# A change to a kernel

A Trainium2 kernel in Tile. Each change is traced through the code before it is run; then its result is given, and at the end why.

## The inputs

From the reference program:

~~~python
D_MODEL = 1024
BATCH = 1
SEQ = 1024
DEPTH = 1
MLA_HEADS = 8
MLA_Q_LORA = 384
MLA_KV_LORA = 256
MLA_NOPE = 64
MLA_ROPE = 32
MLA_V = 64
MLA_W = MLA_HEADS * MLA_V
ROPE_THETA = 10000.0
Q_BLOCK = 128
MLSTM_HEADS = 4
MLSTM_DH = 128
MLSTM_W = MLSTM_HEADS * MLSTM_DH
MLSTM_CHUNK = 64
CONV_WIDTH = 5
D_FF = 4 * D_MODEL
NORM_EPS = 1e-6
IN_SPLITS = (MLA_Q_LORA, MLA_KV_LORA, MLA_ROPE, MLSTM_W, MLSTM_W, MLSTM_W, MLSTM_W, 4 * MLSTM_HEADS, D_MODEL, D_MODEL)
IN_COLS = MLA_Q_LORA + MLA_KV_LORA + MLA_ROPE + 4 * MLSTM_W + 4 * MLSTM_HEADS + 2 * D_MODEL
kernel_name = "hybrid_mla_mlstm_gated_block"
_drawn_inputs = setup_inputs
def setup_inputs(seed: int = 0) -> dict:
    key = jax.random.key(seed)
    ks = jax.random.split(key, 24)
    def nrm(k, shape, fan_in):
        return jax.random.normal(k, shape, jnp.float32) * (fan_in ** -0.5)
    def gain(k, shape):
        return 1.0 + 0.02 * jax.random.normal(k, shape, jnp.float32)
    x = jax.random.normal(ks[0], (BATCH, SEQ, D_MODEL), jnp.float32)
    offset = jax.random.randint(ks[1], (BATCH, 1), 0, 1024, dtype=jnp.int32)
    positions = jnp.arange(SEQ, dtype=jnp.int32)[None, :] + offset
    fgate_base = jnp.linspace(3.0, 6.0, MLSTM_HEADS, dtype=jnp.float32)
    return {
        "x": x,
        "positions": positions,
        "norm_mix_g": gain(ks[2], (DEPTH, D_MODEL)),
        "w_in": nrm(ks[3], (DEPTH, D_MODEL, IN_COLS), D_MODEL),
        "mla_q_norm_g": gain(ks[4], (DEPTH, MLA_Q_LORA)),
        "mla_w_uq": nrm(ks[5], (DEPTH, MLA_Q_LORA, MLA_HEADS * (MLA_NOPE + MLA_ROPE)), MLA_Q_LORA),
        "mla_kv_norm_g": gain(ks[6], (DEPTH, MLA_KV_LORA)),
        "mla_w_ukv": nrm(ks[7], (DEPTH, MLA_KV_LORA, MLA_HEADS * (MLA_NOPE + MLA_V)), MLA_KV_LORA),
        "mlstm_conv_w": nrm(ks[8], (DEPTH, CONV_WIDTH, 1, 2 * MLSTM_W), CONV_WIDTH),
        "mlstm_conv_b": 0.02 * jax.random.normal(ks[9], (DEPTH, 2 * MLSTM_W), jnp.float32),
        "mlstm_igate_b": 0.1 * jax.random.normal(ks[10], (DEPTH, 2, MLSTM_HEADS), jnp.float32),
        "mlstm_fgate_b": fgate_base + 0.1 * jax.random.normal(ks[11], (DEPTH, 2, MLSTM_HEADS), jnp.float32),
        "mlstm_out_norm_g": gain(ks[12], (DEPTH, MLSTM_W)),
        "w_branch_mla": nrm(ks[13], (DEPTH, MLA_W, D_MODEL), MLA_W),
        "w_branch_mlstm": nrm(ks[14], (DEPTH, MLSTM_W, D_MODEL), MLSTM_W),
        "w_out": nrm(ks[15], (DEPTH, D_MODEL, D_MODEL), D_MODEL),
        "norm_mlp_g": gain(ks[16], (DEPTH, D_MODEL)),
        "w_mlp_up": nrm(ks[17], (DEPTH, D_MODEL, D_FF), D_MODEL),
        "w_mlp_down": nrm(ks[18], (DEPTH, D_FF, D_MODEL), D_FF),
        "norm_final_g": gain(ks[19], (D_MODEL,)),
    }
def setup_inputs(seed=0):
    import zlib
    import numpy as np
    out = dict(_drawn_inputs(seed))
    spreads = {}
    factors = {'norm_mix_g': 5.039,
     'mla_q_norm_g': 8.0,
     'mla_kv_norm_g': 8.0,
     'mlstm_conv_b': 64.0,
     'mlstm_igate_b': 64.0,
     'mlstm_out_norm_g': 37.321,
     'norm_mlp_g': 8.96,
     'norm_final_g': 8.171}
    for name, (base, spread) in spreads.items():
        noise = np.random.default_rng([zlib.crc32(name.encode()), seed]).standard_normal(out[name].shape)
        drawn = base * np.exp(spread * noise) if base else spread * noise
        out[name] = __import__('jax').numpy.asarray(drawn.astype(out[name].dtype))
    for name, factor in factors.items():
        out[name] = (out[name] * factor).astype(out[name].dtype)
    return out
~~~

## The kernel

This version passes the check below. Parts that the changes do not touch are left out, as marked.

~~~python
import math
from contextlib import ExitStack
import numpy as np
import concourse.bass as bass
import concourse.tile as tile
from concourse import mybir
from concourse.masks import make_identity
from concourse._compat import with_exitstack
F32 = mybir.dt.float32
F32R = mybir.dt.float32r
I32 = mybir.dt.int32
AF = mybir.ActivationFunctionType
ALU = mybir.AluOpType
AX = mybir.AxisListType
PSUM = bass.MemoryType.PSUM
P = 128
S = 1024
D = 1024
NT = S // P
KT = D // P
EPS = 1e-6
QL, KVL, ROPE, NOPE, VD = 384, 256, 32, 64, 64
MH = 8
LH, DH = 4, 128
DFF = 4096
IN_COLS = 4784
OFF_CQ, OFF_CKV, OFF_MQ, OFF_MK, OFF_MV, OFF_MO, OFF_MG, OFF_GA, OFF_GB = (
    0, 384, 672, 1184, 1696, 2208, 2720, 2736, 3760)
SCALE = (NOPE + ROPE) ** -0.5
CSC = 0.25 * DH ** -0.5
NEG = -1.0e30
VW = DH + 2
@with_exitstack
def kernel_body(ctx: ExitStack, tc: tile.TileContext, x, positions, norm_mix_g, w_in, mla_q_norm_g,
# ... lines 35 to 39 left out
    const = ctx.enter_context(tc.tile_pool(name="const", bufs=1))
    sm = ctx.enter_context(tc.tile_pool(name="small", bufs=4))
    sl = ctx.enter_context(tc.tile_pool(name="slots", bufs=NSLOT))
    wp = ctx.enter_context(tc.tile_pool(name="wp", bufs=NWR))
    dr = ctx.enter_context(tc.tile_pool(name="dr", bufs=16, space=bass.MemoryType.DRAM))
    psa = ctx.enter_context(tc.tile_pool(name="psa", bufs=2, space=PSUM))
    psb = ctx.enter_context(tc.tile_pool(name="psb", bufs=4, space=PSUM))
    ctx.enter_context(nc.allow_non_contiguous_dma(reason="weight column blocks"))
    cnt = [0]
    def nm(p):
        cnt[0] += 1
        return f"{p}{cnt[0]}"
    def slot(shape, dt=F32, p="s"):
        return sl.tile(shape, dt, tag="s", name=nm(p))
    def small(shape, dt=F32, tag="m", bufs=4):
        return sm.tile(shape, dt, tag=tag, name=nm("m"), bufs=bufs)
    def bankA(p="a"):
        return psa.tile([P, 1024], F32, tag="A", name=nm(p))
    def bankB(p="b"):
        return psb.tile([P, 512], F32, tag="B", name=nm(p))
    def dump(name, ap, dst):
        if name in dbg:
            nc.sync.dma_start(out=dst(dbg[name]), in_=ap)
    def split(h, l, src, scale=None, eng=None):
        if scale is None:
            nc.scalar.copy(out=h, in_=src)
            (eng or nc.vector).tensor_tensor(out=l, in0=src, in1=h.bitcast(F32), op=ALU.subtract)
        else:
            nc.scalar.activation(out=h, in_=src, func=AF.Copy, scale=scale)
            nc.vector.scalar_tensor_tensor(out=l, in0=src, scalar=scale, in1=h.bitcast(F32),
                                           op0=ALU.mult, op1=ALU.subtract)
    class Stream:
        def __init__(self, ahead=2, eng=None):
            self.eng = eng or nc.vector
            self.plan, self.where, self.done, self.pos, self.ahead = [], {}, {}, 0, ahead
            self.raw = []
        def add(self, key, w, cols, K):
            N = sum(n for _, n in cols)
            per = max(1, 1024 // N)
            for k0 in range(0, K // P, per):
                kn = min(per, K // P - k0)
                self.plan.append((key, [w[k0 * P:(k0 + kn) * P, c:c + n] for c, n in cols], kn, N))
            self.where[key] = len(self.plan)
        def load(self, upto):
            for i in range(self.pos + len(self.raw), min(len(self.plan), upto)):
                ky, segs, kn, N = self.plan[i]
                raw = wp.tile([P, kn, N], F32, tag="wr", name=nm("wr"))
                o = 0
                for ap in segs:
                    n = ap.shape[-1]
                    nc.sync.dma_start(out=raw[:, :, o:o + n], in_=ap.rearrange("(k p) n -> p k n", p=P))
                    o += n
                self.raw.append(raw)
        def fetch(self, upto):
            while self.pos < min(len(self.plan), upto):
                self.load(self.pos + 1)
                raw = self.raw.pop(0)
                ky, segs, kn, N = self.plan[self.pos]
                self.pos += 1
                h = slot([P, kn, N], F32R, "wh")
                l = slot([P, kn, N], F32R, "wl")
                split(h, l, raw, eng=self.eng)
                self.done.setdefault(ky, []).extend((h[:, k, :], l[:, k, :]) for k in range(kn))
        def get(self, key):
            self.fetch(self.where[key] + self.ahead)
            return self.done.pop(key)
    def urgent(g, off):
        while True:
            with tc.high_priority(offset=off):
                try:
                    c = next(g)
                except StopIteration:
                    return
            yield c
    def woven(*gs):
        gs = [[g, float(tot), 0.0] for g, tot in gs]
        while gs:
            e = min(gs, key=lambda e: e[2] / e[1])
            try:
                c = next(e[0])
                e[2] += c
                yield c
            except StopIteration:
                gs.remove(e)
    clock, later_on = [0.0], []
    def defer(delay, fn):
        later_on.append((clock[0] + delay, fn))
        later_on.sort(key=lambda e: e[0])
    def settle(upto=None):
        while later_on and (upto is None or later_on[0][0] <= upto):
            later_on.pop(0)[1]()
    def weave(*gs):
        for c in woven(*gs):
            clock[0] += c
            settle(clock[0])
    def seq(*gs):
        for g in gs:
            yield from g
    class Tr:
        def __init__(self, kt):
            self.kt = kt
            self.h = [[None] * ((kt + 1) // 2) for _ in range(2)]
            self.l = [[None] * ((kt + 1) // 2) for _ in range(2)]
        def alloc(self, half, j):
            if 2 * j + 1 < self.kt:
                self.h[half][j] = slot([P, 2, 512], F32R, "th")
                self.l[half][j] = slot([P, 2, 512], F32R, "tl")
            elif half == 0:
                h, l = slot([P, 2, 512], F32R, "th"), slot([P, 2, 512], F32R, "tl")
                for i in range(2):
                    self.h[i][j], self.l[i][j] = h[:, i:i + 1, :], l[:, i:i + 1, :]
        def whole(self, half, k):
            return self.h[half][k // 2][:, k % 2, :], self.l[half][k // 2][:, k % 2, :]
        def tile(self, t, k):
            c = slice((t % 4) * P, (t % 4 + 1) * P)
            h, l = self.whole(t // 4, k)
            return h[:, c], l[:, c]
    def nat_mm(ps, tr, t, wts, extra=()):
        n = len(wts)
        for k in range(n):
            xh, xl = tr.tile(t, k)
            wh, wl = wts[k]
            nc.tensor.matmul(out=ps, lhsT=xh, rhs=wh, start=(k == 0), stop=False)
            nc.tensor.matmul(out=ps, lhsT=xh, rhs=wl, start=False, stop=False)
            nc.tensor.matmul(out=ps, lhsT=xl, rhs=wh, start=False, stop=(k == n - 1))
    def tr_mm_halves(ps, tr, wts):
        n = tr.kt
        for half in range(2):
            o = ps[:, half * 512:(half + 1) * 512]
            for k in range(n):
                xh, xl = tr.whole(half, k)
                nc.tensor.matmul(out=o, lhsT=wts[k][0], rhs=xh, start=(k == 0), stop=False)
                nc.tensor.matmul(out=o, lhsT=wts[k][0], rhs=xl, start=False, stop=False)
                nc.tensor.matmul(out=o, lhsT=wts[k][1], rhs=xh, start=False, stop=(k == n - 1))
                yield 0.65
    def tr_mm(ps, tr, wts):
        n = tr.kt
        for k in range(n):
            for half in range(2):
                xh, xl = tr.whole(half, k)
                o = ps[:, half * 512:(half + 1) * 512]
                nc.tensor.matmul(out=o, lhsT=wts[k][0], rhs=xh, start=(k == 0), stop=False)
                nc.tensor.matmul(out=o, lhsT=wts[k][0], rhs=xl, start=False, stop=False)
            for half in range(2):
                xh, _ = tr.whole(half, k)
                o = ps[:, half * 512:(half + 1) * 512]
                nc.tensor.matmul(out=o, lhsT=wts[k][1], rhs=xh, start=False, stop=(k == n - 1))
            yield 1.3
    wi = w_in[0]
    HD = NOPE + ROPE
    GROUPS = ((0, 1, 2), (3, 4, 5), (6, 7))
    FC = 2
    w_ml, w_ga, w_la, w_at, w_mg, w_ff = Stream(2), Stream(1), Stream(3), Stream(0), Stream(), Stream()
    for h in range(LH):
        cols = [(OFF_MV + h * DH, DH), (OFF_MO + h * DH, DH)]
        if h == 0:
            w_ml.add(("vo", h), wi, cols + [(OFF_MG, 16)], D)
        for i, off in enumerate((OFF_MQ, OFF_MK)):
            w_ml.add(("qk", h, i), wi, [(off + h * DH, DH)], D)
        if h > 0:
            w_ml.add(("vo", h), wi, cols, D)
    for m in range(8):
        w_ga.add(("ga", m), wi, [(OFF_GA + m * P, P)], D)
    for m in range(8):
        w_ga.add(("gb", m), wi, [(OFF_GB + m * P, P)], D)
        w_ga.add(("wb", m), w_branch_mlstm[0], [(m * P, P)], LH * DH)
    w_la.add("cq", wi, [(OFF_CQ, QL)], D)
    w_la.add("ckv", wi, [(OFF_CKV, KVL + ROPE)], D)
    for hs in GROUPS:
        w_at.add(("uq", hs[0]), mla_w_uq[0], [(hs[0] * HD, len(hs) * HD)], QL)
        w_at.add(("ukv", hs[0]), mla_w_ukv[0], [(hs[0] * P, len(hs) * P)], KVL)
    for m in range(8):
        w_mg.add(("wa", m), w_branch_mla[0], [(m * P, P)], MH * VD)
    for n in range(2):
        w_mg.add(("wo", n), w_out[0], [(n * 512, 512)], D)
    NF = DFF // P
    order = [("up", 0)]
    for f0 in range(0, NF, FC):
        order += [("up", f) for f in range(f0 + 1, min(f0 + FC + 1, NF))] + [("dn", f) for f in range(f0, f0 + FC)]
    for kind, f in order:
        if kind == "up":
            w_ff.add((kind, f), w_mlp_up[0], [(f * P, P)], D)
        else:
            w_ff.add((kind, f), w_mlp_down[0][f * P:(f + 1) * P], [(0, D)], P)
    xt = [slot([P, 1024], F32, "x") for _ in range(8)]
    def load_x(*ts):
        for t in ts:
            nc.sync.dma_start(out=xt[t], in_=x[0, t * P:(t + 1) * P, :])
    boot = slot([P, 1024], F32, "boot")
    nc.scalar.dma_start(out=boot[0:8, 0:P], in_=norm_mix_g[0].rearrange("(k p) -> k p", p=P))
    load_x(0, 1)
    nc.scalar.dma_start(out=boot[0:8, P:2 * P].bitcast(I32), in_=positions[0].rearrange("(c p) -> c p", p=P))
    w_ml.load(1)
    load_x(2, 3)
    w_ml.load(3)
    load_x(4, 5, 6, 7)
    stage = boot[0:80, 0:P]
    pos_i, pos_f = boot[0:8, P:2 * P].bitcast(I32), boot[0:8, 2 * P:3 * P]
    tri = [boot[:, (3 + d) * P:(4 + d) * P] for d in range(2)]
    gates = boot[:, 5 * P:6 * P].rearrange("p (i d c h) -> p i d c h", i=2, d=2, c=8)
    rr = boot[:, 6 * P:6 * P + 64]
    ident = boot[:, 7 * P:8 * P]
    make_identity(nc, ident)
    identr = const.tile([P, P], F32R, name="identr")
    nc.vector.tensor_copy(out=identr, in_=ident)
    ident = identr.bitcast(F32)
    ones_c = const.tile([P, 1], F32, name="ones_c")
    nc.vector.memset(ones_c, 1.0)
    negm = []
    for d in range(2):
        t = tri[d]
        nc.gpsimd.memset(t, 1.0)
        sgn = 1 if d == 0 else -1
        nc.gpsimd.affine_select(out=t, in_=t, pattern=[[sgn, P]], compare_op=ALU.is_ge, fill=0.0, base=0,
                                channel_multiplier=-sgn)
        r = const.tile([P, P], F32R, name=f"neg{d}")
        nc.vector.tensor_scalar(out=r, in0=t, scalar1=-NEG, scalar2=NEG, op0=ALU.mult, op1=ALU.add)
        negm.append(r)
    mhalf = const.tile([P, 4], F32, name="mhalf")
    nc.gpsimd.memset(mhalf, -0.5)
    def rstd(mean, n):
        t = small([P, 4], tag="rs0")
        nc.gpsimd.tensor_scalar(out=t[:, :n], in0=mean, scalar1=EPS, scalar2=1.0, op0=ALU.add, op1=ALU.mult)
        r = small([P, 4], tag="rs1")
        nc.gpsimd.tensor_tensor(out=r[:, :n], in0=t[:, :n], in1=mhalf[:, :n], op=ALU.pow)
        return r
    vec_rows = [("gmix", norm_mix_g, 8), ("gq", mla_q_norm_g, 3), ("gkv", mla_kv_norm_g, 2),
                ("cb", mlstm_conv_b, 8), ("go", mlstm_out_norm_g, 4), ("gmlp", norm_mlp_g, 8)]
    vo, r0 = {}, 0
    for n, ap, k in vec_rows:
        vo[n] = r0
        r0 += k
    vo["cw"] = r0
    r0 += 40
    bias_bc = const.tile([P, 2, 2, 4], F32, name="bias_bc")
    pv = bankB()
    nc.tensor.transpose(out=pv[:, 0:8], in_=stage[0:8], identity=ident[0:8, 0:8])
    vmix = const.tile([P, 8], F32, name="vmix")
    nc.vector.tensor_copy(out=vmix, in_=pv[:, 0:8])
    vecs = const.tile([P, 80], F32, name="vecs")
    def load_vecs():
        for n, ap, k in vec_rows[1:]:
            nc.sync.dma_start(out=stage[vo[n]:vo[n] + k, :], in_=ap[0].rearrange("(k p) -> k p", p=P))
        nc.sync.dma_start(out=stage[vo["cw"]:r0, :], in_=mlstm_conv_w[0, :, 0, :].rearrange("j (m p) -> (j m) p", p=P))
        nc.sync.dma_start(out=bias_bc[:, 0], in_=mlstm_igate_b.broadcast_to([P, 2, 4]))
        nc.sync.dma_start(out=bias_bc[:, 1], in_=mlstm_fgate_b.broadcast_to([P, 2, 4]))
    def late_vecs():
        pv = bankB()
        nc.tensor.transpose(out=pv[:, 0:r0], in_=stage[0:r0], identity=ident[0:r0, 0:r0])
        nc.vector.tensor_copy(out=vecs[:, 0:r0], in_=pv[:, 0:r0])
        nc.vector.tensor_scalar(out=vecs[:, vo["go"]:vo["go"] + 4], in0=vecs[:, vo["go"]:vo["go"] + 4], scalar1=0.5,
                                scalar2=None, op0=ALU.mult)
    def vec(n, i):
        return vecs[:, vo[n] + i:vo[n] + i + 1]
    xT = Tr(8)
    def norm_x(t):
        ms = small([P, 4], tag="ms")
        jk = slot([P, 1024], F32, "j")
        nc.scalar.activation(out=jk, in_=xt[t], func=AF.Square, scale=1.0 / 32.0, accum_out=ms[:, 0:1])
        r = rstd(ms[:, 0:1], 1)
        if t == 0:
            nc.vector.tensor_scalar(out=xt[t], in0=xt[t], scalar1=r[:, 0:1], scalar2=None, op0=ALU.mult)
        else:
            nc.gpsimd.tensor_scalar(out=xt[t], in0=xt[t], scalar1=r[:, 0:1], scalar2=1.0, op0=ALU.mult, op1=ALU.mult)
    def transpose_x(q):
        half, c = q // 2, slice((q % 2) * 256, (q % 2) * 256 + 256)
        for k2 in range(4):
            if q % 2 == 0:
                xT.alloc(half, k2)
            pb = bankB()
            for i in range(2):
                for j in range(2):
                    nc.tensor.transpose(out=pb[:, (i * 2 + j) * P:(i * 2 + j + 1) * P],
                                        in_=xt[q * 2 + j][:, (k2 * 2 + i) * P:(k2 * 2 + i + 1) * P], identity=ident)
            for i in range(2):
                h, l = xT.whole(half, k2 * 2 + i)
                split(h[:, c], l[:, c], pb[:, i * 256:(i + 1) * 256], vmix[:, k2 * 2 + i:k2 * 2 + i + 1])
    norm_x(0)
    norm_x(1)
    load_vecs()
    w_ml.fetch(1)
    norm_x(2)
    norm_x(3)
    transpose_x(0)
    w_ml.fetch(3)
    transpose_x(1)
    for t in range(4, 8):
        norm_x(t)
    w_ml.fetch(w_ml.where["vo", 0] + 1)
    posT = const.tile([P, 8], F32, name="posT")
    def positions_in():
        nc.gpsimd.tensor_copy(out=pos_f, in_=pos_i)
        pp = bankB()
        nc.tensor.transpose(out=pp[:, 0:8], in_=pos_f, identity=ident[0:8, 0:8])
        nc.vector.tensor_copy(out=posT, in_=pp[:, 0:8])
    rot = {}
    def rotary():
# ... lines 337 to 345 left out
        for w in range(2):
            nc.vector.tensor_tensor(out=ang[:, w], in0=posT.unsqueeze(2).broadcast_to([P, 8, 16]),
                                    in1=invt.unsqueeze(1).broadcast_to([P, 8, 16]), op=ALU.mult)
            nc.vector.tensor_scalar(out=cyc[:, w], in0=ang[:, w], scalar1=float(np.float32(1 / (2 * math.pi))),
                                    scalar2=0.25 if w == 0 else 0.0, op0=ALU.mult, op1=ALU.add)
        nc.vector.tensor_scalar(out=cyc, in0=cyc, scalar1=12582912.0, scalar2=None, op0=ALU.add)
        nc.vector.tensor_scalar(out=cyc, in0=cyc, scalar1=12582912.0, scalar2=None, op0=ALU.subtract)
        c1 = 6.28125
        c2 = float(np.float32(math.ldexp(round(math.ldexp(2 * math.pi - c1, 20)), -20)))
        c3 = float(np.float32(2 * math.pi - c1 - c2))
        for cc in (c1, c2, c3):
            nc.vector.scalar_tensor_tensor(out=ang, in0=cyc, scalar=-cc, in1=ang, op0=ALU.mult, op1=ALU.add)
        nc.vector.tensor_scalar(out=ang[:, 0], in0=ang[:, 0], scalar1=math.pi / 2, scalar2=None, op0=ALU.add)
        nc.vector.tensor_scalar(out=ang, in0=ang, scalar1=-3.1415925, scalar2=3.1415925, op0=ALU.max, op1=ALU.min)
        nc.scalar.activation(out=cs, in_=ang, func=AF.Sin)
        dump("cs", cs, lambda o: o)
        cos2, sin2 = [tab[:, w * 256:(w + 1) * 256].rearrange("p (t a i) -> p t a i", t=8, a=2) for w in range(2)]
        nc.vector.tensor_copy(out=cos2, in_=cs[:, 0].unsqueeze(2).broadcast_to([P, 8, 2, 16]))
        nc.vector.tensor_scalar(out=sin2[:, :, 0, :], in0=cs[:, 1], scalar1=-1.0, scalar2=None, op0=ALU.mult)
        nc.vector.tensor_copy(out=sin2[:, :, 1, :], in_=cs[:, 1])
        rot.update(cos=cos2, sin=sin2, k=tab[:, 512:768].rearrange("p (t d) -> p t d", t=8))
    G = {}
    def gt(n, shape=(P, 64), dt=F32):
        return const.tile(list(shape), dt, name="g_" + n)
    def gs(gtmp):
        i = [0]
        def take(shape=(P, 64), dt=F32):
            n = int(np.prod(shape[1:]))
            ap = gtmp[0:shape[0], i[0]:i[0] + n]
            i[0] += n
            if len(shape) == 3:
                ap = ap.rearrange("p (a b) -> p a b", a=shape[1])
            return ap
        return take
    def v4(ap):
        return ap.rearrange("p (d c h) -> p d c h", d=2, c=8)
# ... lines 382 to 429 left out
        gmx, bl, cmn = gb[:, 0], gb[:, 1], gb[:, 2]
# ... lines 431 to 471 left out
    def mlstm_in(h):
        v, th, qk = {}, {}, []
        def vo():
            wt = w_ml.get(("vo", h))
            N = 2 * DH + (16 if h == 0 else 0)
# ... lines 477 to 501 left out
        def conv():
            for i in range(2):
# ... lines 504 to 512 left out
                for j in (0, 1, 3, 4):
                    o = j - 2
                    a, b = max(0, -o), min(S, S - o)
                    nc.vector.scalar_tensor_tensor(out=acc[:, a:b], in0=raw[:, a + o:b + o],
                                                   scalar=vec("cw", j * 8 + m), in1=acc[:, a:b], op0=ALU.mult,
                                                   op1=ALU.add)
                def silu(raw=raw, acc=acc):
                    nc.scalar.activation(out=raw, in_=acc, func=AF.Tanh, scale=0.5)
                    nc.vector.scalar_tensor_tensor(out=acc, in0=raw, scalar=1.0, in1=acc, op0=ALU.add, op1=ALU.mult)
                    defer(DCONV[1], parts)
                def parts(acc=acc):
                    hh = slot([P, 1024], F32R, "qh")
                    ll = slot([P, 1024], F32R, "ql")
                    split(hh, ll, acc)
                    qk.append((acc, hh, ll))
# ... lines 528 to 531 left out
    def mlstm_core(h):
        settle()
        v, th, ((_, qh, ql), (k2, kh, kl)) = inp.pop(h)
# ... lines 535 to 565 left out
        W = [None, None]
# ... lines 567 to 584 left out
        def st(c, d):
            return cst[c // 4][:, c % 4, d, :]
# ... lines 587 to 640 left out
        def squares(q, nd):
            ms = small([P, 4], tag="ms")
            for c in range(4):
                nc.scalar.activation(out=nd[:, c, 0, 0:DH], in_=y[:, q * 4 + c, :], func=AF.Square, scale=DH ** -0.5,
                                     accum_out=ms[:, c:c + 1])
            r = rstd(ms[:, 0:4], 4)
            defer(DY[2], lambda: gate(q, r))
        def gate(q, r):
            for c in range(4):
                cc = q * 4 + c
                nc.vector.scalar_tensor_tensor(out=y[:, cc, :], in0=y[:, cc, :], scalar=r[:, c:c + 1],
                                               in1=th[:, cc, :], op0=ALU.mult, op1=ALU.mult)
# ... lines 653 to 682 left out
    def flip_y():
        settle()
        for h in range(LH):
            for q in range(2):
                if h % 2 == 0:
                    yT_tr.alloc(q, h // 2)
                pb = bankB()
                for c in range(4):
                    nc.tensor.transpose(out=pb[:, c * P:(c + 1) * P], in_=ynat[h][:, q * 4 + c, :], identity=ident)
                a, b = yT_tr.whole(q, h)
                split(a, b, pb, vec("go", h))
                yield 0.45
    siga, brb = [], []
    def gate_a(ms):
        for m in ms:
            wt = w_ga.get(("ga", m))
            pa = bankA()
            yield from tr_mm(pa, xT, wt)
            s = slot([P, 1024], F32, "sg")
            nc.scalar.activation(out=s, in_=pa, func=AF.Tanh, scale=0.5)
            nc.vector.tensor_scalar(out=s, in0=s, scalar1=0.5, scalar2=0.5, op0=ALU.mult, op1=ALU.add)
            dt_ = dr.tile([P, 1024], F32, tag="siga", name=nm("da"), bufs=8)
            nc.sync.dma_start(out=dt_, in_=s)
            siga.append(dt_)
    def gate_b():
        for m in range(8):
# ... lines 709 to 720 left out
            dt_ = dr.tile([P, 1024], F32, tag="brb", name=nm("db"), bufs=8)
# ... lines 722 to 724 left out
    up = {}
    cq, ckv = Tr(3), Tr(2)
    def rope(dst, src, t, hn, eng):
        s4 = src.rearrange("p h (a i) -> p h a i", a=2)
        d4 = dst.rearrange("p h (a i) -> p h a i", a=2)
        tmp = small([P, 3, 2, 16], tag="rp", bufs=2)[:, 0:hn]
        sin, cos = (rot[n][:, t].unsqueeze(1).broadcast_to([P, hn, 2, 16]) for n in ("sin", "cos"))
        eng.tensor_tensor(out=tmp, in0=s4[:, :, ::-1, :], in1=sin, op=ALU.mult)
        eng.tensor_tensor(out=d4, in0=s4, in1=cos, op=ALU.mult)
        eng.tensor_tensor(out=d4, in0=d4, in1=tmp, op=ALU.add)
    def latents():
        def flip(tr, kn, g, half, cn):
            for k in range(kn):
                if k % 2 == 0:
                    tr.alloc(half, k // 2)
                pb = bankB()
                for j in range(4):
                    nc.tensor.transpose(out=pb[:, j * P:(j + 1) * P], in_=cn[j // 2][:, j % 2, k * P:(k + 1) * P],
                                        identity=ident)
                h_, l_ = tr.whole(half, k)
                split(h_, l_, pb, vec(g, k))
                yield 0.45
# ... lines 747 to 777 left out
    TIN, TCORE, TMM = 42.0, 14.5, 10.4
# ... lines 779 to 790 left out
    def up_flip(half, qs, QK):
        for i in range(len(QK)):
            for w in range(2):
                pb = bankB()
                for j in range(4):
                    nc.tensor.transpose(out=pb[0:HD, j * P:(j + 1) * P], in_=qs[j][:, w, i, :], identity=ident)
                tt = slot([P, 2, 512], F32R, "qkT")
                split(tt[0:HD, 0], tt[0:HD, 1], pb[0:HD, :], SCALE if w == 0 else None)
                QK[i][w].append(tt)
                yield 0.45
    def up_first(heads):
        hn, h0 = len(heads), heads[0]
        wq, wkv = w_at.get(("uq", h0)), w_at.get(("ukv", h0))
        per = 1024 // (hn * P)
        per = 4 if per >= 4 else 2
        VV = [slot([P, per, hn, 2, VD], F32R, "vv") for _ in range(8 // per)]
        QK = [[[], []] for _ in heads]
        for half in range(2):
            qs = []
            for j in range(4):
                t = half * 4 + j
                pa = bankA()
                nat_mm(pa[:, 0:hn * HD], cq, t, wq)
                nat_mm(pa[:, 512:512 + hn * P], ckv, t, wkv)
                pq = pa[:, 0:hn * HD].rearrange("p (h d) -> p h d", h=hn)
                pk = pa[:, 512:512 + hn * P].rearrange("p (h d) -> p h d", h=hn)
                qk_ = slot([P, 2, hn, HD], F32, "qk")
                nc.scalar.copy(out=qk_[:, 0], in_=pq)
                nc.scalar.copy(out=qk_[:, 1, :, 0:NOPE], in_=pk[:, :, 0:NOPE])
                rope(qk_[:, 0, :, NOPE:HD], qk_[:, 0, :, NOPE:HD], t, hn, nc.gpsimd)
                nc.gpsimd.tensor_copy(out=qk_[:, 1, :, NOPE:HD],
                                      in_=rot["k"][:, t:t + 1, :].broadcast_to([P, hn, ROPE]))
                vt = VV[t // per][:, t % per]
                split(vt[:, :, 0, :], vt[:, :, 1, :], pk[:, :, NOPE:P])
                qs.append(qk_)
                yield 2.1
                if h0 == 0 and t == 1:
                    yield from up.pop("last flip")
            if half == 0:
                if h0 == 0:
                    q0 = qs
                else:
                    yield from up_flip(0, qs, QK)
            elif h0 == 0:
                yield from up_flip(0, q0, QK)
        up[h0] = (VV, QK, qs)
    def up_second(heads):
        VV, QK, qs = up.pop(heads[0])
        for i, hd in enumerate(heads):
            qkv[hd] = (QK[i][0], QK[i][1], [v[:, j, i] for v in VV for j in range(v.shape[1])])
        yield from up_flip(1, qs, QK)
    probs = {}
    def scores(hd, q):
        Q, K, _ = qkv[hd]
        probs[hd, q] = []
        for j in range(2):
            t = (q * 2 + j) % 4
            qt = Q[q // 2][0:HD, :, t * P:(t + 1) * P]
            pa = bankA()
            for kk in range(2):
                o = pa[:, kk * 512:(kk + 1) * 512]
                kt_ = K[kk][0:HD]
                nc.tensor.matmul(out=o, lhsT=qt[:, 0], rhs=kt_[:, 0], start=True, stop=False)
                nc.tensor.matmul(out=o, lhsT=qt[:, 0], rhs=kt_[:, 1], start=False, stop=False)
                nc.tensor.matmul(out=o, lhsT=qt[:, 1], rhs=kt_[:, 0], start=False, stop=True)
            with tc.high_priority(offset=HP):
                st_ = small([P, 4], tag="st", bufs=12)
                nc.vector.tensor_reduce(out=st_[:, 0:1], in_=pa, axis=AX.X, op=ALU.max, negate=True)
                pn = slot([P, 1024], F32, "P")
                nc.scalar.activation(out=pn, in_=pa, func=AF.Exp, bias=st_[:, 0:1], accum_out=st_[:, 1:2])
            nc.vector.reciprocal(out=st_[:, 2:3], in_=st_[:, 1:2])
            nc.gpsimd.tensor_scalar(out=pn, in0=pn, scalar1=st_[:, 2:3], scalar2=1.0, op0=ALU.mult, op1=ALU.mult)
            probs[hd, q].append(pn)
            yield 1.3
    steps, pts, av = [], {}, {}
    def flip_p(step):
        hd, q, k2 = step
        Pn = probs[hd, q]
        pb = bankB()
        for k in range(2):
            for j in range(2):
                nc.tensor.transpose(out=pb[:, (k * 2 + j) * P:(k * 2 + j + 1) * P],
                                    in_=Pn[j][:, (k2 * 2 + k) * P:(k2 * 2 + k + 1) * P], identity=ident)
        pt = slot([P, 2, 512], F32R, "pt")
        split(pt[:, 0], pt[:, 1], pb)
        pts[step] = pt
    def apply_v(step):
        hd, q, k2 = step
        VV = qkv[hd][2]
        if k2 == 0:
            av[0] = bankB("av")
        po = av[0]
        pt = pts.pop(step)
        for k in range(2):
            kt = k2 * 2 + k
# ... lines 886 to 889 left out
        if k2 == 3:
            lo, hi = (slice(0, 64), slice(64, 128)) if hd % 2 == 0 else (slice(64, 128), slice(0, 64))
            yo = yA[hd // 2][lo, q * 256:(q + 1) * 256]
            nc.scalar.copy(out=yo, in_=po[hi, 0:256])
            nc.vector.tensor_tensor(out=yo, in0=po[lo, 0:256], in1=yo, op=ALU.add)
    LAG, FLAG = 2, 4
    pend = []
    def values():
        hd, q = pend.pop(0)
        for k2 in range(4):
            steps.append((hd, q, k2))
            flip_p(steps[-1])
            yield 0.44
            if len(steps) > FLAG:
                apply_v(steps.pop(0))
                yield 0.43
    def attend(hd):
        for q in range(4):
            if len(pend) < LAG:
                yield from scores(hd, q)
            else:
                yield from woven((scores(hd, q), 2.6), (values(), 3.5))
            pend.append((hd, q))
    for n, heads in enumerate(GROUPS):
        if n == 0:
            weave((up_first(heads), 1.0))
            rest = up_second(heads)
            next(rest)
            next(rest)
            weave((attend(0), 21.0), (rest, 8.0))
        for hd in heads[1 if n == 0 else 0:-1]:
            if hd == heads[-2] and n + 1 < len(GROUPS):
                w_at.fetch(2 * n + 4)
            weave((attend(hd), 1.0))
        if n + 1 < len(GROUPS):
            weave((attend(heads[-1]), 24.4), (up_first(GROUPS[n + 1]), 19.5))
            weave((values(), 3.5), (up_second(GROUPS[n + 1]), 2.7))
        else:
            w_mg.fetch(1)
            weave((attend(heads[-1]), 1.0))
    w_mg.fetch(2)
    while pend:
        weave((values(), 1.0))
    while steps:
        apply_v(steps.pop(0))
    for m in range(4):
        dump("y_attn", yA[m], lambda o, m=m: o[m])
    yAt = Tr(4)
    for half in range(2):
        for k in range(4):
            if k % 2 == 0:
                yAt.alloc(half, k // 2)
            a, b = yAt.whole(half, k)
            split(a, b, yA[k][:, half * 512:(half + 1) * 512])
    mg = Tr(8)
    for m in range(8):
        if m % 2 == 0:
            for half in range(2):
                mg.alloc(half, m // 2)
        wt = w_mg.get(("wa", m))
        sa = slot([P, 1024], F32, "sa")
        nc.sync.dma_start(out=sa, in_=siga[m])
        sb = slot([P, 1024], F32, "sb")
        nc.sync.dma_start(out=sb, in_=brb[m])
        pa = bankA()
        weave(((tr_mm_halves if m == 0 else tr_mm)(pa, yAt, wt), 1.0))
        nc.vector.tensor_tensor(out=sa, in0=pa, in1=sa, op=ALU.mult)
        nc.vector.tensor_tensor(out=sa, in0=sa, in1=sb, op=ALU.add)
        for half in range(2):
            a, b = mg.whole(half, m)
            split(a, b, sa[:, half * 512:(half + 1) * 512])
    wo = [w_mg.get(("wo", n)) for n in range(2)]
    w_ff.fetch(1)
    x2T = Tr(8)
    xm = []
    for half in range(2):
        xn = []
        ms = small([P, 4], tag="ms")
        for j in range(4):
            t = half * 4 + j
            xx = slot([P, 1024], F32, "xm")
            nc.sync.dma_start(out=xx, in_=x[0, t * P:(t + 1) * P, :])
            pa = bankA()
            for n in range(2):
                nat_mm(pa[:, n * 512:(n + 1) * 512], mg, t, wo[n])
            nc.vector.tensor_tensor(out=xx, in0=pa, in1=xx, op=ALU.add)
            dump("xmid", xx, lambda o, t=t: o[t])
            y = slot([P, 1024], F32, "xn")
            nc.scalar.activation(out=y, in_=xx, func=AF.Square, scale=1.0 / 32.0, accum_out=ms[:, j:j + 1])
            r = rstd(ms[:, j:j + 1], 1)
            nc.vector.tensor_scalar(out=y, in0=xx, scalar1=r[:, 0:1], scalar2=None, op0=ALU.mult)
            xm.append(xx)
            xn.append(y)
        for k in range(8):
            if k % 2 == 0:
                x2T.alloc(half, k // 2)
            pb = bankB()
            for j in range(4):
                nc.tensor.transpose(out=pb[:, j * P:(j + 1) * P], in_=xn[j][:, k * P:(k + 1) * P], identity=ident)
            h_, l_ = x2T.whole(half, k)
            split(h_, l_, pb, vec("gmlp", k))
    hidden = {}
    def up(f):
        pa = bankA()
        weave(((tr_mm_halves if f == 0 else tr_mm)(pa, x2T, w_ff.get(("up", f))), 1.0))
        r = slot([P, 1024], F32, "u")
        nc.scalar.activation(out=r, in_=pa, func=AF.Relu)
        nc.vector.tensor_tensor(out=r, in0=pa, in1=r, op=ALU.mult)
        a, b = slot([P, 1024], F32R, "hh"), slot([P, 1024], F32R, "hl")
        split(a, b, r)
        hidden[f] = (a, b)
    up(0)
    for f0 in range(0, NF, FC):
        for f in range(f0 + 1, min(f0 + FC + 1, NF)):
            up(f)
        hid = [hidden.pop(f) for f in range(f0, f0 + FC)]
        wd = [w_ff.get(("dn", f))[0] for f in range(f0, f0 + FC)]
        last = f0 + FC == NF
        if last:
            gf = slot([P, 1024], F32, "gf")
            nc.sync.dma_start(out=gf, in_=norm_final_g.unsqueeze(0).broadcast_to([P, 1024]))
        def down(t, i, pos):
            a, b = hid[i]
            wh, wl = wd[i]
            ts_ = slice(t * P, (t + 1) * P)
            for n in range(2):
                c = slice(n * 512, (n + 1) * 512)
                nc.tensor.matmul(out=pos[n], lhsT=a[:, ts_], rhs=wh[:, c], start=(i == 0), stop=False)
                nc.tensor.matmul(out=pos[n], lhsT=a[:, ts_], rhs=wl[:, c], start=False, stop=False)
            for n in range(2):
                c = slice(n * 512, (n + 1) * 512)
                nc.tensor.matmul(out=pos[n], lhsT=b[:, ts_], rhs=wh[:, c], start=False, stop=(i == FC - 1))
        def finish(t, pos):
            with tc.high_priority(offset=HPM):
                for n in range(2):
                    c = slice(n * 512, (n + 1) * 512)
                    nc.vector.tensor_tensor(out=xm[t][:, c], in0=pos[n], in1=xm[t][:, c], op=ALU.add)
            if last:
                ms = small([P, 4], tag="ms")
                y = slot([P, 1024], F32, "o")
                nc.scalar.activation(out=y, in_=xm[t], func=AF.Square, scale=1.0 / 32.0, accum_out=ms[:, 0:1])
                r = rstd(ms[:, 0:1], 1)
                nc.vector.scalar_tensor_tensor(out=y, in0=xm[t], scalar=r[:, 0:1], in1=gf, op0=ALU.mult, op1=ALU.mult)
                nc.sync.dma_start(out=out[0, t * P:(t + 1) * P, :], in_=y)
        for t2 in range(4):
            pair = [(t, [bankB(), bankB()]) for t in (2 * t2, 2 * t2 + 1)]
            if last and t2 == 0:
                for i in range(FC):
                    for t, pos in pair:
                        down(t, i, pos)
                for t, pos in pair:
                    finish(t, pos)
            else:
                for t, pos in pair:
                    for i in range(FC):
                        down(t, i, pos)
                    finish(t, pos)
NSLOT, NWR, HP, HPM, HPC, DCONV, DY = 47, 3, 30, 60, 0, (7.0, 3.0), (0.5, 2.0, 2.5)
_INS = ["x", "positions", "norm_mix_g", "w_in", "mla_q_norm_g", "mla_w_uq", "mla_kv_norm_g", "mla_w_ukv",
        "mlstm_conv_w", "mlstm_conv_b", "mlstm_igate_b", "mlstm_fgate_b", "mlstm_out_norm_g", "w_branch_mla",
        "w_branch_mlstm", "w_out", "norm_mlp_g", "w_mlp_up", "w_mlp_down", "norm_final_g"]
def kernel(**inputs):
    import concourse.bacc as _bacc
    from concourse.bass_utils import run_bass_kernel_spmd as _run
    nc = _bacc.Bacc("TRN2", target_bir_lowering=False, num_devices=1)
    arrays, args = {}, []
    for name in _INS:
        a = np.ascontiguousarray(inputs[name])
        arrays[f"in_{name}"] = a
        args.append(nc.dram_tensor(f"in_{name}", a.shape, mybir.dt.from_np(a.dtype), kind="ExternalInput").ap())
    args.append(nc.dram_tensor("out_0", (1, S, D), F32, kind="ExternalOutput").ap())
    with tile.TileContext(nc) as tc:
        kernel_body(tc, *args)
    r = _run(nc, [arrays], core_ids=[0])
    return r.results[0]["out_0"]
~~~

## The check

Each version is built for the chip and then run in the instruction-level simulator with its race detector on. The run must end, and the outputs must be finite and agree with the reference within bounds. A version can fail by a data race, a semaphore race, a deadlock, NaN or inf, wrong values, a read of memory that it has not written, or a refusal by the build. The simulator fills memory that was never written with NaN and refuses most reads of bytes that still belong to an earlier tile. Tile gives a tile its slot at its first write; tiles of one tag take their slots in the order in which the code first writes them, while other ready work may be reordered; a deadlock over slots is found when the kernel is built.

## Change 1, to the kernel above

~~~diff
--- before.py
+++ after.py
@@ -188,8 +188,7 @@
     wi = w_in[0]
     HD = NOPE + ROPE
     GROUPS = ((0, 1, 2), (3, 4, 5), (6, 7))
-    FC = 2
-    w_ml, w_ga, w_la, w_at, w_mg, w_ff = Stream(2), Stream(1), Stream(3), Stream(0), Stream(), Stream()
+    w_ml, w_ga, w_la, w_at, w_mg = Stream(2), Stream(1), Stream(3), Stream(0), Stream()
     for h in range(LH):
         cols = [(OFF_MV + h * DH, DH), (OFF_MO + h * DH, DH)]
         if h == 0:
@@ -213,14 +212,6 @@
     for n in range(2):
         w_mg.add(("wo", n), w_out[0], [(n * 512, 512)], D)
     NF = DFF // P
-    order = [("up", 0)]
-    for f0 in range(0, NF, FC):
-        order += [("up", f) for f in range(f0 + 1, min(f0 + FC + 1, NF))] + [("dn", f) for f in range(f0, f0 + FC)]
-    for kind, f in order:
-        if kind == "up":
-            w_ff.add((kind, f), w_mlp_up[0], [(f * P, P)], D)
-        else:
-            w_ff.add((kind, f), w_mlp_down[0][f * P:(f + 1) * P], [(0, D)], P)
     xt = [slot([P, 1024], F32, "x") for _ in range(8)]
     def load_x(*ts):
         for t in ts:
@@ -959,9 +950,104 @@
             a, b = mg.whole(half, m)
             split(a, b, sa[:, half * 512:(half + 1) * 512])
     wo = [w_mg.get(("wo", n)) for n in range(2)]
-    w_ff.fetch(1)
-    x2T = Tr(8)
-    xm = []
+    class Pair:
+        def __init__(self, p):
+            self.p, self.ops = p, {}
+        def load(self, n=2):
+            self.raw = []
+            for j in range(n):
+                raw = wp.tile([P, 8, P], F32, tag="wr", name=nm("wr"))
+                c = (2 * self.p + j) * P
+                nc.sync.dma_start(out=raw, in_=w_mlp_up[0][:, c:c + P].rearrange("(k p) n -> p k n", p=P))
+                self.raw.append(raw)
+        def plain(self):
+            a = self.raw[0]
+            h, l = slot([P, 8, P], F32R, "wh"), slot([P, 8, P], F32R, "wl")
+            split(h, l, a)
+            self.ops["11"], self.ops["12"] = (h[:, 0:4], l[:, 0:4]), (h[:, 4:8], l[:, 4:8])
+        def sums(self):
+            a, b = self.raw
+            u, v = slot([P, 2, 4, P], F32, "ws"), slot([P, 2, 4, P], F32, "ws")
+            nc.vector.tensor_tensor(out=u[:, 0], in0=b[:, 0:4], in1=b[:, 4:8], op=ALU.add)
+            nc.vector.tensor_tensor(out=u[:, 1], in0=u[:, 0], in1=a[:, 0:4], op=ALU.subtract)
+            h, l = slot([P, 2, 4, P], F32R, "wh"), slot([P, 2, 4, P], F32R, "wl")
+            split(h, l, u)
+            self.ops["S1"], self.ops["S2"] = [(h[:, i], l[:, i]) for i in range(2)]
+            nc.vector.tensor_tensor(out=v[:, 0], in0=a[:, 0:4], in1=b[:, 0:4], op=ALU.subtract)
+            nc.vector.tensor_tensor(out=v[:, 1], in0=a[:, 4:8], in1=u[:, 1], op=ALU.subtract)
+            h, l = slot([P, 2, 4, P], F32R, "wh"), slot([P, 2, 4, P], F32R, "wl")
+            split(h, l, v)
+            self.ops["S3"], self.ops["S4"] = [(h[:, i], l[:, i]) for i in range(2)]
+            w = slot([P, 2, 4, P], F32R, "w22")
+            split(w[:, 0], w[:, 1], b[:, 4:8])
+            self.ops["22"] = (w[:, 0], w[:, 1])
+    NP = DFF // P // 2
+    pairs = [Pair(p) for p in range(NP)]
+    EARLY = 3
+    B = {}
+    hidd = [dr.tile([P, 1024], F32, tag="hid", name=nm("hid"), bufs=DFF // P) for _ in range(DFF // P)]
+    xmd = [dr.tile([P, 1024], F32, tag="xmd", name=nm("xmd"), bufs=8) for _ in range(8)]
+    def product(o, a, b, first):
+        ah, al = pairs_op[a]
+        for k in range(4):
+            bh, bl = B[b][k // 2]
+            bh, bl = bh[:, k % 2], bl[:, k % 2]
+            for i, (x_, y_) in enumerate(((ah, bh), (ah, bl), (al, bh))):
+                nc.tensor.matmul(out=o, lhsT=x_[:, k], rhs=y_, start=(first and k == 0 and i == 0),
+                                 stop=(k == 3 and i == 2), skip_group_check=True)
+    early = {}
+    def up_first(p):
+        nonlocal pairs_op
+        pairs_op = pairs[p].ops
+        b1 = bankB()
+        product(b1, "11", "11", True)
+        t = slot([P, 2, 512], F32, "mu")
+        nc.scalar.copy(out=t[:, 0], in_=b1)
+        product(b1, "12", "21", False)
+        r = slot([P, 2, 512], F32, "r")
+        nc.scalar.copy(out=r[:, 0], in_=b1)
+        early[p] = (t, r)
+    def activate(p, j, r):
+        nc.scalar.activation(out=r, in_=r, func=AF.Relu)
+        nc.scalar.activation(out=r, in_=r, func=AF.Square)
+        nc.sync.dma_start(out=hidd[2 * p + j], in_=r.rearrange("p a n -> p (a n)"))
+    def up_pair(p):
+        nonlocal pairs_op
+        if p not in early:
+            pairs_op = pairs[p].ops
+            b1 = bankB()
+            t = slot([P, 2, 512], F32, "mu")
+            r0 = slot([P, 2, 512], F32, "r")
+            product(b1, "11", "11", True)
+            nc.scalar.copy(out=t[:, 0], in_=b1)
+        else:
+            t, r0 = early.pop(p)
+            b1 = None
+        pairs_op = pairs[p].ops
+        add = lambda o, x_, y_: nc.vector.tensor_tensor(out=o, in0=x_, in1=y_, op=ALU.add)
+        u3 = slot([P, 512], F32, "u3")
+        r1 = slot([P, 2, 512], F32, "r")
+        b2 = bankB()
+        product(b2, "S2", "T2", True)
+        add(t[:, 1], b2, t[:, 0])
+        if b1 is not None:
+            product(b1, "12", "21", False)
+            nc.scalar.copy(out=r0[:, 0], in_=b1)
+        product(b2, "S3", "T3", False)
+        add(u3, b2, t[:, 0])
+        b3 = bankB()
+        product(b3, "S1", "T1", True)
+        add(r1[:, 1], b3, u3)
+        product(b2, "22", "T4", False)
+        add(r1[:, 0], b2, t[:, 0])
+        activate(p, 1, r1)
+        product(b3, "S4", "22", False)
+        add(r0[:, 1], b3, t[:, 1])
+        activate(p, 0, r0)
+    pairs_op = None
+    pairs[0].load(1)
+    pairs[0].plain()
+    blk = {}
     for half in range(2):
         xn = []
         ms = small([P, 4], tag="ms")
@@ -974,36 +1060,78 @@
                 nat_mm(pa[:, n * 512:(n + 1) * 512], mg, t, wo[n])
             nc.vector.tensor_tensor(out=xx, in0=pa, in1=xx, op=ALU.add)
             dump("xmid", xx, lambda o, t=t: o[t])
+            nc.sync.dma_start(out=xmd[t], in_=xx)
             y = slot([P, 1024], F32, "xn")
             nc.scalar.activation(out=y, in_=xx, func=AF.Square, scale=1.0 / 32.0, accum_out=ms[:, j:j + 1])
             r = rstd(ms[:, j:j + 1], 1)
             nc.vector.tensor_scalar(out=y, in0=xx, scalar1=r[:, 0:1], scalar2=None, op0=ALU.mult)
-            xm.append(xx)
             xn.append(y)
-        for k in range(8):
-            if k % 2 == 0:
-                x2T.alloc(half, k // 2)
-            pb = bankB()
-            for j in range(4):
-                nc.tensor.transpose(out=pb[:, j * P:(j + 1) * P], in_=xn[j][:, k * P:(k + 1) * P], identity=ident)
-            h_, l_ = x2T.whole(half, k)
-            split(h_, l_, pb, vec("gmlp", k))
-    hidden = {}
-    def up(f):
-        pa = bankA()
-        weave(((tr_mm_halves if f == 0 else tr_mm)(pa, x2T, w_ff.get(("up", f))), 1.0))
-        r = slot([P, 1024], F32, "u")
-        nc.scalar.activation(out=r, in_=pa, func=AF.Relu)
-        nc.vector.tensor_tensor(out=r, in0=pa, in1=r, op=ALU.mult)
+        for q in range(4):
+            f = slot([P, 2, 512], F32, "xf")
+            for i in range(2):
+                k = 2 * q + i
+                pb = bankB()
+                for j in range(4):
+                    nc.tensor.transpose(out=pb[:, j * P:(j + 1) * P], in_=xn[j][:, k * P:(k + 1) * P], identity=ident)
+                nc.scalar.activation(out=f[:, i], in_=pb, func=AF.Copy, scale=vec("gmlp", k))
+            blk[q // 2, half, q % 2] = f
+            if half == 0 or q // 2 == 1:
+                h, l = slot([P, 2, 512], F32R, "bh"), slot([P, 2, 512], F32R, "bl")
+                split(h, l, f)
+                B.setdefault(f"{q // 2 + 1}{half + 1}", []).append((h, l))
+        if half == 0:
+            for p in range(EARLY):
+                if p > 0:
+                    pairs[p].load(1)
+                    pairs[p].plain()
+                up_first(p)
+    def block(name, q, o, a, b):
+        nc.vector.tensor_tensor(out=o, in0=a, in1=b, op=ALU.subtract)
+        h, l = slot([P, 2, 512], F32R, "bh"), slot([P, 2, 512], F32R, "bl")
+        split(h, l, o)
+        B.setdefault(name, []).append((h, l))
+    pairs[0].load()
+    pairs[0].sums()
+    t1, t2 = {}, {}
+    for q in range(2):
+        t1[q], t2[q] = slot([P, 2, 512], F32, "xt"), slot([P, 2, 512], F32, "xt")
+        nc.vector.tensor_tensor(out=t1[q], in0=blk[0, 1, q], in1=blk[0, 0, q], op=ALU.subtract)
+        block("T2", q, t2[q], blk[1, 1, q], t1[q])
+    for q in range(2):
+        block("T3", q, blk[0, 1, q], blk[1, 1, q], blk[0, 1, q])
+    for q in range(2):
+        h, l = slot([P, 2, 512], F32R, "bh"), slot([P, 2, 512], F32R, "bl")
+        split(h, l, t1[q])
+        B.setdefault("T1", []).append((h, l))
+    for q in range(2):
+        block("T4", q, blk[1, 0, q], blk[1, 0, q], t2[q])
+    for p in range(NP):
+        if p + 1 < NP:
+            pairs[p + 1].load()
+            if p + 1 >= EARLY:
+                pairs[p + 1].plain()
+            pairs[p + 1].sums()
+        up_pair(p)
+        pairs[p] = None
+    FC = 4
+    xm = []
+    for t in range(8):
+        xx = slot([P, 1024], F32, "xm")
+        nc.sync.dma_start(out=xx, in_=xmd[t])
+        xm.append(xx)
+    def down_in(f):
+        u = wp.tile([P, 1024], F32, tag="wr", name=nm("u"))
+        nc.sync.dma_start(out=u, in_=hidd[f])
         a, b = slot([P, 1024], F32R, "hh"), slot([P, 1024], F32R, "hl")
-        split(a, b, r)
-        hidden[f] = (a, b)
-    up(0)
+        split(a, b, u)
+        raw = wp.tile([P, 1024], F32, tag="wr", name=nm("wr"))
+        nc.sync.dma_start(out=raw, in_=w_mlp_down[0][f * P:(f + 1) * P, :])
+        h, l = slot([P, 1024], F32R, "wh"), slot([P, 1024], F32R, "wl")
+        split(h, l, raw)
+        return (a, b), (h, l)
+    nxt = [down_in(f) for f in range(FC)]
     for f0 in range(0, NF, FC):
-        for f in range(f0 + 1, min(f0 + FC + 1, NF)):
-            up(f)
-        hid = [hidden.pop(f) for f in range(f0, f0 + FC)]
-        wd = [w_ff.get(("dn", f))[0] for f in range(f0, f0 + FC)]
+        hid, wd = [n[0] for n in nxt], [n[1] for n in nxt]
         last = f0 + FC == NF
         if last:
             gf = slot([P, 1024], F32, "gf")
@@ -1031,9 +1159,10 @@
                 r = rstd(ms[:, 0:1], 1)
                 nc.vector.scalar_tensor_tensor(out=y, in0=xm[t], scalar=r[:, 0:1], in1=gf, op0=ALU.mult, op1=ALU.mult)
                 nc.sync.dma_start(out=out[0, t * P:(t + 1) * P, :], in_=y)
+        nxt = []
         for t2 in range(4):
             pair = [(t, [bankB(), bankB()]) for t in (2 * t2, 2 * t2 + 1)]
-            if last and t2 == 0:
+            if f0 == 0 and t2 == 0:
                 for i in range(FC):
                     for t, pos in pair:
                         down(t, i, pos)
@@ -1044,7 +1173,9 @@
                     for i in range(FC):
                         down(t, i, pos)
                     finish(t, pos)
-NSLOT, NWR, HP, HPM, HPC, DCONV, DY = 47, 3, 30, 60, 0, (7.0, 3.0), (0.5, 2.0, 2.5)
+            if not last:
+                nxt.append(down_in(f0 + FC + t2))
+NSLOT, NWR, HP, HPM, HPC, DCONV, DY = 46, 4, 30, 60, 0, (7.0, 3.0), (0.5, 2.0, 2.5)
 _INS = ["x", "positions", "norm_mix_g", "w_in", "mla_q_norm_g", "mla_w_uq", "mla_kv_norm_g", "mla_w_ukv",
         "mlstm_conv_w", "mlstm_conv_b", "mlstm_igate_b", "mlstm_fgate_b", "mlstm_out_norm_g", "w_branch_mla",
         "w_branch_mlstm", "w_out", "norm_mlp_g", "w_mlp_up", "w_mlp_down", "norm_final_g"]
~~~

### Trace

1. Hunks in order.
- a: drops `FC = 2` and the `w_ff` stream.
- b: drops the `order` plan of up/down weights.
- c: adds `Pair` (`wr` raw [P,8,128]; `s` slots wh/wl/ws/w22), DRAM tags `hid` (32 bufs) and `xmd` (8), `product` into `bankB` tiles with `skip_group_check=True`, a second `up_first`, `activate`, `up_pair`.
- d: spills `xx` to `xmd`; builds `blk` and `B` blocks; three early pairs; T1..T4; pair loop; `FC = 4`; reloads `xm`; `down_in`.
- e: interleaved case moves to `f0 == 0`; `nxt` prefetch per `t2`; NSLOT 47→46, NWR 3→4.

2. Algebra. `a` = first hidden chunk, `b` = second; A11=`a[:,0:4]`, A12=`a[:,4:8]`, A21=`b[:,0:4]`, A22=`b[:,4:8]`. B name is K-half then token half. S1=A21+A22, S2=S1−A11, S3=A11−A21, S4=A12−S2. T1=B12−B11, T2=B22−T1, T3=B22−B12, T4=B21−T2 (the negative of Winograd's).
- `t[:,0]`=P1; `r0[:,0]`=P1+A12·B21=C11.
- `t[:,1]`=P6+P1; `u3`=P6+P7+P1; `r1[:,1]`=P5+u3=C22.
- `r1[:,0]`=P6+P7+A22(B21−T2)+P1=C21.
- `r0[:,1]`=P5+S4·B22+P6+P1=C12.
Layout [token half, 512] flattens to tokens 0..1023, and `hidd[2p+j]` matches `w_mlp_down` rows. Relu then Square equals the old `pa*relu(pa)`. In `product`, k=3 uses `B[b][1][:,1]`: K-tile 3 of that half, matching `x_[:, 3]`.

3. Key clash? `ops` "22" is a weight, `B["22"]` an activation; separate dicts. B["11"] (q=0,1), B["21"] (q=2,3) come from half 0, B["22"] from half 1; B12 is never split and never asked for. In-place blocks: T3 overwrites `blk[0,1,q]` after `t1` read it; T4 overwrites `blk[1,0,q]` after its split; T1 splits `t1`, which `block("T2")` only reads. Early pairs 0..2 need only "11","12" in `up_first`, and only S*/"22" later, supplied by `sums()` after a full `load()` of both chunks. The second `up_first` is defined after the attention loop has finished; `nonlocal pairs_op` binds to `pairs_op = None`. The dict `up` is no longer shadowed.

4. PSUM accumulation after a read. `product(b1,"11","11",True)` starts with `start=True`, writes all 512 columns, ends with `stop`; ScalarE copies; `product(b1,"12","21",False)` has no start. Does it add? The Trainium skill, PSUM — Partial Sum Buffer, states that `last_mm` has no effect, bits stay set until the next first matmul on that bank, and engine reads leave them alone. Each tile owns its bank while live, so b1 (two products), b2 (three), b3 (two) accumulate. Tile orders the copy before the next matmul as same-tile read then write. Whether `skip_group_check` lifts every check on a reopened group, the Trainium skill does not say; this stays open.

5. Tag B, 4 bufs. `up_pair` takes b1,b2,b3. Pair p+1's b1 takes the fourth slot; its b2 needs one freed: pair p's b1, last read by `r0[:,0]`, which depends on nothing later. In `down`, four tiles are live; the next pair waits on `finish`, which needs only `xm`.

6. Tag `wr`, 4 bufs. `load()` holds 2; released by `plain`/`sums`, which need `s` slots only. `down_in` raws are released by their split. SBUF: 47+3 = 46+4 = 50 buffers of about 4 KiB per partition, the count unchanged; `u3` at 2 KiB fits a slot.

7. Slots `s` in the half loop, limit 46. Persistent: `mg` 2×4×2=16, `wo` 2×4 chunks×2=16, total 32; `xm` is no longer held.
- Half 0: pair 0 wh/wl 2, `xn` 4, one `xx`: 39. Transposes: `f`,h,l per q: 41, 44, then 47 at q=2 if `xn` and all `mg` were held. `xn` is held until q=3. But `mg` half 0 (8 slots) is last read by t=3, before these: 24+2+4+12 = 42.
- Early pairs: `xn` gone, 38; `up_first(0)` +2 −2; pairs 1, 2 add t,r and transient weights: 24+12+6=42, peak 44.
- Half 1, t=4: 42+`xx`+`xn`=44; t=5: 45; t=6: 42+2+`xx`+`y`=46; t=7: 42+3+`xx`=46, and `y` is the 47th? `xx` of t=7 is live while `y` is written. Yet `y`'s first write follows the add that reads `pa`, so t=7's matmuls have run and `mg`, `wo` have no readers left: 24 free. More is released earlier: `mg.tile` readers span t=4..7, so nothing before. At t=6 exactly 46 suffices, since `xx` of t=4,5 free after their `xmd` store and scale. Could the t=7 `xx` load take a slot early? First writes follow code order: xx6, y6, xx7; xx7 takes xx6's slot after release. No cycle, with zero margin.
- `blk[0,0,q]` stay until `t1`; counted in the 12. Long-lived slots (`boot`, rotary `tab`) release at their last read; `boot`'s readers sit partly in left-out lines, and the printed ones precede attention. One slot held past this point would deadlock; none is shown.

8. After half 1: B11,B21 8, blk half 0 4, early 6, half 1 `f` 4, B22 4 = 26. `sums(0)`: at most +7, keeps 5 → 31. `t1`,`t2` 4, T2 4 → 39, `blk[0,0]` freed → 37; T3 +4 → 41, four `f` freed → 37; T1 +4 −2 → 39; T4 +4 → 43, then −4 → 39. Check: B 28, early 6, weights 5.
- p=0: `sums(1)`: u, v, h, l: `u` written, h,l next, then `v`: 43; h,l → 45 with `u` freed after `v[:,1]`: 44; w22, `v` freed: 44. `up_pair(0)`: `u3`,`r1` → 46. Ends freeing 5+4 → 37.
- p=1: → 42, 44; ends at 35. p=2: `plain(3)`+`sums(3)`: B28+early2+5+7=42, +2=44.
- Middle p=8: 28+7+7=42, +t, r0, u3, r1=46. First-write order t, u3-or-r0; "11"/"12" free after `product(b1,"12",..)`. Fits. p=15: no prefetch, 39.

9. Down phase: `xm` 8, `nxt` 16, prefetch up to 16, =40; last group 8+16+`gf`+`y`. `down_in(f0+4+t2)` covers f=4..31, last at f0=24, t2=3. `stop=(i == FC - 1)` uses FC=4. `hidd` and `xmd` are pool DRAM tiles, each written whole before its reload, tracked by Tile as tile accesses.

10. Earlier phases lose one slot (47→46) and `w_ff.fetch(1)` no longer matters there. The mLSTM and attention peaks depend on left-out lines and cannot be counted; a build deadlock there is possible, unproven.

11. Engines: DVE adds read one PSUM input each; ScalarE copies fp32; DVE subtracts are SBUF at partition 0. Hi/lo splits keep Winograd's error near fp32 level. In-place Relu→Square on ScalarE is a same-tile dependency Tile syncs.

12. No certain fault was found. The riskiest new access is the no-start matmul onto `b1`/`b2`/`b3` after a read, closed by the first product's matmul with `start=(first and k == 0 and i == 0)` writing all 512 columns and so setting the whole bank's bits. The largest residual risk is slot deadlock at 46 with zero margin, then a refusal of the reopened group. The forecast is a pass.

Verdict before the run: it passes the check (chance of passing: 62 in 100).

### Result

The version passed the check.

## Why change 1 passed

A near version deadlocked:

~~~text
DeadlockException: Deadlock detected!
Tile wr1544_9455 (needed by I-9456, InstDMACopy from kernel.py::961) is waiting for a slot of tag 'wr' of pool 'wp' (bufs=3); all of that tag's slots are held by wr1495_9107, wr1496_9109, wr1543_9453.
Tile a1569_9650 (needed by I-9651, InstMatmult from kernel.py::162) is waiting for a slot of tag 'A' of pool 'psa' (bufs=2); all of that tag's slots are held by a1559_9530, a1564_9590.
If the tiles on a line above must be live at the same time, raise bufs= for their tag or give some of them another tag.
  line 1191, in kernel: with tile.TileContext(nc) as tc:
~~~

From that version to this one:

~~~diff
--- before.py
+++ after.py
@@ -954,7 +954,7 @@
         def __init__(self, p):
             self.p, self.ops = p, {}
-        def load(self):
+        def load(self, n=2):
             self.raw = []
-            for j in range(2):
+            for j in range(n):
                 raw = wp.tile([P, 8, P], F32, tag="wr", name=nm("wr"))
                 c = (2 * self.p + j) * P
@@ -1046,5 +1046,5 @@
         activate(p, 0, r0)
     pairs_op = None
-    pairs[0].load()
+    pairs[0].load(1)
     pairs[0].plain()
     blk = {}
@@ -1083,5 +1083,5 @@
             for p in range(EARLY):
                 if p > 0:
-                    pairs[p].load()
+                    pairs[p].load(1)
                     pairs[p].plain()
                 up_first(p)
@@ -1091,4 +1091,5 @@
         split(h, l, o)
         B.setdefault(name, []).append((h, l))
+    pairs[0].load()
     pairs[0].sums()
     t1, t2 = {}, {}
@@ -1107,6 +1108,6 @@
     for p in range(NP):
         if p + 1 < NP:
+            pairs[p + 1].load()
             if p + 1 >= EARLY:
-                pairs[p + 1].load()
                 pairs[p + 1].plain()
             pairs[p + 1].sums()
@@ -1175,5 +1176,5 @@
             if not last:
                 nxt.append(down_in(f0 + FC + t2))
-NSLOT, NWR, HP, HPM, HPC, DCONV, DY = 47, 3, 30, 60, 0, (7.0, 3.0), (0.5, 2.0, 2.5)
+NSLOT, NWR, HP, HPM, HPC, DCONV, DY = 46, 4, 30, 60, 0, (7.0, 3.0), (0.5, 2.0, 2.5)
 _INS = ["x", "positions", "norm_mix_g", "w_in", "mla_q_norm_g", "mla_w_uq", "mla_kv_norm_g", "mla_w_ukv",
         "mlstm_conv_w", "mlstm_conv_b", "mlstm_igate_b", "mlstm_fgate_b", "mlstm_out_norm_g", "w_branch_mla",
~~~

The tight place is the lifetime of the `wr` raws of the early pairs. `plain()` reads only `self.raw[0]`; `sums()` reads both raws and stands after the half loop. The rule comes from the check and the message: a tag has `bufs` slots, a slot frees after its last reader, and tiles of one tag are first written in code order.

In the near version `load()` fetched two raws per early pair and kept them for `sums()`. The message shows `wr1495`, `wr1496` (pair 0, by the `nm` counter) and `wr1543` holding all 3 slots while `wr1544` (pair 1's second raw, 48 names after `wr1496`) waits. `wr1543` frees only in `pairs[1].sums()`, which reads `wr1544`. Pair 0's raws free only in `pairs[0].sums()`. Its `ws` tiles follow pair 2's `wh` in tag `s`, and `wh` needs a raw ordered behind `wr1544`: a cycle. The wait on tag `A` is a consequence: `a1559`, `a1564` and `a1569` are by the same counter the `pa` tiles of t=4, 5 and 6, and half 1's `pa` tiles free only after the add with `xx`, a later `s` tile. The build found this, so no program existed.

Here `pairs[0].load(1)` and `pairs[p].load(1)` fetch one raw, which `plain()` frees at once. `pairs[0].load()` and the unconditional `pairs[p + 1].load()` reload both chunks just before `sums()`. NWR 4 alone would by count still block, with pairs 0 and 1 holding four slots (not run).

The trace in hindsight. The "zero margin" of steps 7 and 12 is false: the matmuls of t=6 and t=7 need only a slot of tag `A`, so they can run once the adds of t=4 and t=5 are done, and they free the 24 slots of `mg` and `wo`. Step 3 came closest to the deciding point: early pairs need only "11" and "12", and `sums()` follows a full `load()`. Step 6 closed `wr` without tracing `load(1)`, the line that prevents the cycle, and step 12 ranked other risks above it. The peaks of 46 in steps 7 and 8 are upper bounds. In step 8 the two "S1"/"S2" tiles have no reader left when `r1` is first written, so p=0 needs at most 45, and in a middle pair the two "11"/"12" tiles are free before `r0` is first written. Step 10 and the `boot` remark in step 7 rested on left-out lines; step 4 left the check on a reopened group open. The result settles that 46 `s` slots suffice and that build and simulator accept the reopened PSUM groups; on the chip that accumulation is not run and rests on the Trainium skill, PSUM — Partial Sum Buffer.

To carry over. When a change runs part of a stage early, list for each small-`bufs` tag every tile loaded early with its last reader. Check that this reader does not stand, in some tag's first-write order, behind work that needs another slot of that tag.
